# A change to a kernel

A Trainium2 kernel in raw Bass. Each change is traced through the code before it is run; then its result is given, and at the end why.

## The inputs

From the reference program:

~~~python
D_MODEL = 1024
BATCH = 1
SEQ = 512
DEPTH = 2
N_A_LAYERS = DEPTH // 2
N_B_LAYERS = DEPTH - N_A_LAYERS
Q_BLOCK = 128
NEG_INF = -1e30
NORM_EPS = 1e-6
NSA_HEADS = 16
NSA_GROUPS = 4
NSA_HPG = NSA_HEADS // NSA_GROUPS
NSA_DH = 64
CMP_BLOCK = 32
CMP_STRIDE = 16
CMP_HIDDEN = 256
SLC_BLOCK = 64
SLC_TOP = 16
WINDOW = 512
FORCE_SCORE = 1e4
NSA_IN_WIDTH = NSA_HEADS * NSA_DH + 6 * NSA_GROUPS * NSA_DH + 3 * NSA_HEADS
MLA_HEADS = 8
QK_NOPE = 128
QK_ROPE = 64
MLA_V = 128
Q_LORA = 384
KV_LORA = 256
ROPE_THETA = 10000.0
FFN_HIDDEN = -(-8 * D_MODEL // (3 * 256)) * 256
_gather_bg = jax.vmap(jax.vmap(lambda src, idx: src[idx]))
N_MIXERS = 2
N_GDN_LAYERS = (DEPTH + N_MIXERS - 1) // N_MIXERS
N_GLA_LAYERS = DEPTH // N_MIXERS
CHUNK = 64
CONV_K = 4
GDN_HEADS = 8
GDN_DK = 128
GDN_DV = 256
GDN_KEY = GDN_HEADS * GDN_DK
GDN_VAL = GDN_HEADS * GDN_DV
GDN_QKV = 2 * GDN_KEY + GDN_VAL
GDN_IN = GDN_QKV + GDN_VAL + 2 * GDN_HEADS
GLA_HEADS = 4
GLA_DK = 128
GLA_DV = 256
def setup_inputs(seed=0):
    out = dict(first_inputs(seed))
    for name, value in second_inputs(seed + 1).items():
        if name != "x":
            out[name + "_2"] = value
    return out
def setup_inputs(seed=0):
    import zlib
    import numpy as np
    out = dict(_drawn_inputs(seed))
    spreads = {}
    factors = {'a_attn_norm': 3.999,
     'a_q_norm': 8.0,
     'a_kcmp_norm': 8.0,
     'a_kslc_norm': 8.0,
     'a_kwin_norm': 8.0,
     'a_cmp_pos_k': 8.0,
     'a_cmp_pos_v': 5.612,
     'a_cmp_k_b1': 8.0,
     'a_cmp_v_b1': 8.0,
     'kv_norm': 8.0,
     'kv_c_norm': 8.0,
     'kv_k_norm': 8.0,
     'b_attn_norm': 8.0,
     'b_q_a_norm': 8.0,
     'b_q_norm': 8.0,
     'gdn_norm_w_2': 8.0,
     'gla_b_gk_2': 6.682,
     'gla_norm_w_2': 8.0}
    for name, (base, spread) in spreads.items():
        noise = np.random.default_rng([zlib.crc32(name.encode()), seed]).standard_normal(out[name].shape)
        drawn = base * np.exp(spread * noise) if base else spread * noise
        out[name] = jnp.asarray(drawn.astype(out[name].dtype))
    for name, factor in factors.items():
        out[name] = (out[name] * factor).astype(out[name].dtype)
    return out
~~~

## The kernel

This version passes the check below. Parts that the changes do not touch are left out, as marked.

~~~python
from contextlib import ExitStack
import numpy as np
import concourse.bass as bass
from concourse import mybir
P = 128
F32, F32R = mybir.dt.float32, mybir.dt.float32r
ALU = mybir.AluOpType
ACT = mybir.ActivationFunctionType
AX_X = mybir.AxisListType.X
T = 512
D = 1024
TT = T // P
# ... lines 13 to 25 left out
GDN_HEADS, GDN_DK, GDN_DV = 8, 128, 256
GLA_HEADS, GLA_DK, GLA_DV, GLA_RANK = 4, 128, 256, 16
NORM_EPS, LN_EPS, RMS_EPS, L2_EPS = 1e-6, 1e-5, 1e-6, 1e-6
# ... lines 29 to 48 left out
class Steps:
    def __init__(self, eng, sem):
        self.eng, self.sem, self.base, self.k, self.i, self.per = eng, sem, 0, 0, None, 0
    def begin(self, i, per, first=0):
        self.start = self.base + self.k
        self.base, self.k, self.i, self.per = self.start - first * per, 0, i, per
# ... lines 55 to 71 left out
def build_in(nc, io, ctx):
    def sb(name, *shape):
        return ctx.enter_context(nc.sbuf_tensor(name + "_sb", [P, *shape], F32))
    def sb_parts(name, *shape):
        with nc.sbuf_tensor(name + "_sb", [P, *shape], F32) as plain:
            pass
        return plain, ctx.enter_context(nc.sbuf_tensor(name + "_parts", [P, *shape], F32R))
    half = [""]
    sems = {}
    def S(name):
        if name not in sems:
            sems[name] = nc.alloc_semaphore(name + half[0])
        return sems[name]
    xT = sb("xT", DC, T)
    hT, h_hi = sb_parts("hT", DC, T)
    ring, lo_ring = zip(*[sb_parts(f"panel{s}", TILES, P) for s in range(SLOTS)])
    vec = sb("vec", NVEC)
    ident = sb("ident", P)
# ... lines 90 to 94 left out
    with nc.sbuf_tensor("arena_sb", [P, ARENA], F32) as arena:
        pass
    hi_ring = [ctx.enter_context(nc.sbuf_tensor(f"panel{s}_upper", [P, TILES, P], F32R)) for s in range(SLOTS)]
    h_lo = ctx.enter_context(nc.sbuf_tensor("h_lower", [P, DC, T], F32R))
    with nc.sbuf_tensor("late_sb", [P, ARENA - AFTER_SPLIT], F32) as late_plain:
        pass
    late_parts = ctx.enter_context(nc.sbuf_tensor("late_parts", [P, ARENA - AFTER_SPLIT], F32R))
    ps = ctx.enter_context(nc.psum_tensor("ps", [P, 8, 512], F32))
# ... lines 103 to 105 left out
    def take(*dims, parts=False):
        n = int(np.prod(dims))
        at = carved[0]
        carved[0] += n
        assert carved[0] <= arena.shape[1], carved[0]
        def shaped(flat):
            if len(dims) == 1:
                return flat
            if len(dims) == 2:
                return flat.rearrange("p (a b) -> p a b", a=dims[0])
            return flat.rearrange("p (a b c) -> p a b c", a=dims[0], b=dims[1])
        if parts:
            return tuple(shaped(part[:, at - AFTER_SPLIT:at - AFTER_SPLIT + n]) for part in (late_plain, late_parts))
        return shaped(arena[:, at:at + n])
# ... lines 120 to 145 left out
    mm = nc.tensor.matmul
    def high(out, src):
        return nc.vector.tensor_copy(out, src)
    def low(out, src, hi, engine=nc.vector):
        return engine.tensor_tensor(out, src, hi.bitcast(F32), ALU.subtract)
    def mm3(out, w, x, start, stop, skip_group_check=False):
        (w_hi, w_lo), (x_hi, x_lo) = w, x
        mm(out, w_hi, x_hi, start=start, stop=False, skip_group_check=skip_group_check)
        mm(out, w_hi, x_lo, start=False, stop=False, skip_group_check=skip_group_check)
        return mm(out, w_lo, x_hi, start=False, stop=stop, skip_group_check=skip_group_check)
    def split_panel(dve, link, slot, i=0):
# ... lines 157 to 162 left out
    def spread4(m, n=TT):
        return m.rearrange("p (a b) -> p a b", a=1).broadcast_to([P, n, P])
    def token_sums(out, squares):
        for t in range(TT):
            for e, sq in enumerate(squares):
                last = mm(out[:, t:t + 1], sq[:, t * P:(t + 1) * P], ones[0:sq.shape[0], 0:1], start=e == 0, stop=e == len(squares) - 1)
        return last
# ... lines 170 to 242 left out
        before = [u for u in range(w) if TURNS[u][2] == TURNS[w][2]]
# ... lines 244 to 275 left out
    def tok(t):
# ... lines 277 to 280 left out
        pair, rest = divmod(v, PAIR_STEPS)
# ... lines 282 to 327 left out
    def pe_nsa(pe):
# ... lines 329 to 333 left out
        w_hi, w_lo = parts_of(N_KC)
# ... lines 335 to 342 left out
        def unit(p, hb):
# ... lines 344 to 346 left out
            w_hi, w_lo = parts_of(p)
# ... lines 348 to 504 left out
        def values(v):
            pair, pieces = pair_step(v)
            bank = 6 + pair % 2
# ... lines 508 to 577 left out
    def act_nsa(act):
        def upper_x(c):
            act.wait_ge(S(f"x{c}_landed"), 16)
            nc.scalar.activation(h_hi[:, c, :], xT[:, c, :], ACT.Copy, scale=V("a_attn_norm", c)).then_inc(S("n_x_upper"), 1)
            nc.scalar.activation(n_squares[:, c, :], xT[:, c, :], ACT.Square).then_inc(S("n_x_square"), 1)
# ... lines 583 to 593 left out
        def square(p, hb):
# ... lines 595 to 598 left out
            nc.scalar.activation(n_sqs[hb], ps[:, N_BANK[p] + hb, :], ACT.Square).then_inc(S("n_sq"), 1)
# ... lines 600 to 687 left out
        nc.scalar.activation(n_sqs[1][:, 0:DH], ps[:, 4, PIECE:PIECE + DH], ACT.Square, accum_out=kc_sum).then_inc(S("n_kcmp_summed"), 1)
# ... lines 689 to 717 left out
        def upper_o(pair):
            act.wait_ge(S("n_valued"), (pair + 1) * PAIR_STEPS)
            nc.scalar.copy(h_hi[:, pair, :], ps[:, 6 + pair % 2, :]).then_inc(S("n_o_upper"), 1)
# ... lines 721 to 745 left out
    def dve_nsa(dve, link):
# ... lines 747 to 952 left out
        def lower_o(pair):
            dve.wait_ge(S("n_o_upper"), pair + 1)
            low(h_lo[:, pair, :], ps[:, 6 + pair % 2, :], h_hi[:, pair, :]).then_inc(S("n_o_split"), 1)
# ... lines 956 to 1136 left out
    def act_ffn_start(act, f, gain):
        for c in range(DC):
# ... lines 1139 to 1142 left out
            nc.scalar.activation(ffn_square[c % 2] if c else ffn_total, xT[:, c, :], ACT.Square).then_inc(S("ffn_squared"), 1)
# ... lines 1144 to 1168 left out
    def pe_ffn(pe, f):
        x_hi, x_lo = ffn_x[f]
        def plain(b):
            slot = gu_slot(f, b)
            w_hi, w_lo = split_ready(pe, slot, b // 3)
# ... lines 1174 to 1184 left out
        def product(b, name, x, bank, begins):
            _, w_lo, w_hi = weights(f, name, b)
# ... lines 1187 to 1278 left out
    def act_ffn(act, f):
# ... lines 1280 to 1295 left out
        def silu(b):
# ... lines 1297 to 1300 left out
            nc.scalar.activation(ffn_silu[b % 2], ffn_silu[b % 2], ACT.Silu).then_inc(S("ffn_silu"), 1)
# ... lines 1302 to 1348 left out
    def dve_ffn(dve, link, f, ahead=False):
# ... lines 1350 to 1607 left out
        pair, t = divmod(v, TT)
# ... lines 1609 to 1625 left out
    def pe_mla(pe):
# ... lines 1627 to 1629 left out
        def latent(k):
# ... lines 1631 to 1634 left out
            w_hi, w_lo = parts_of(p)
# ... lines 1636 to 1660 left out
        def unit(n):
# ... lines 1662 to 1666 left out
            w_hi, w_lo = parts_of(p)
# ... lines 1668 to 1797 left out
    def act_mla(act):
# ... lines 1799 to 1805 left out
        def upper_x(c):
            act.wait_ge(S("ffn_added"), after("ffn0", "added", c + 1))
            nc.scalar.copy(h_hi[:, c, :], xT[:, c, :]).then_inc(S("m_x_upper"), 1)
# ... lines 1809 to 1821 left out
        for t in range(TT):
            act.wait_ge(S("m_kv_turned"), t + 1)
            nc.scalar.copy(h_hi[:, QLC:QLC + KVC, tokens(t)], ps[:, 2 * t + 1, 0:KV_LORA].rearrange("p (c n) -> p c n", c=KVC)).then_inc(S("m_kv_upper"), 1)
        def upper_q(t):
            act.wait_ge(S("m_q_turned"), t + 1)
            nc.scalar.copy(h_hi[:, 0:QLC, tokens(t)], ps[:, 2 * t, 0:LQ].rearrange("p (c n) -> p c n", c=QLC)).then_inc(S("m_q_upper"), 1)
        upper_q(0)
        act.wait_ge(S("m_zkv_out"), TT)
        for t in range(TT):
            nc.scalar.activation(m_sqs[t // 2][:, t % 2 * KV_LORA:(t % 2 + 1) * KV_LORA], zst[:, t, LQ:LQ + KV_LORA], ACT.Square, accum_out=z_sum[:, t:t + 1]).then_inc(S("m_z_summed"), 1)
        act.wait_ge(S("m_lat_var"), 1)
        nc.scalar.activation(lat_std[:, :, :], lat_std[:, :, :], ACT.Sqrt).then_inc(S("m_lat_std"), 1)
        def square(n, e):
# ... lines 1835 to 1837 left out
            nc.scalar.activation(m_sqs[e % 2], ps[:, 2 * (n % TT) + 1, :], ACT.Square).then_inc(S("m_sq"), 1)
# ... lines 1839 to 1860 left out
        for n in range(V_FIRST, QR_FIRST):
# ... lines 1862 to 1871 left out
            if b == 3:
                if t:
                    act.wait_ge(S("m_zq_summed"), t)
                nc.scalar.activation(m_sqs[0][:, 0:LQ], zst[:, t, 0:LQ], ACT.Square, accum_out=zq_sum[:, t:t + 1]).then_inc(S("m_zq_summed"), 1)
# ... lines 1876 to 1928 left out
    def dve_mla_tail(dve, link):
# ... lines 1930 to 1936 left out
        def lower_x(c):
            dve.wait_ge(S("m_x_upper"), c + 1)
            low(h_lo[:, c, :], xT[:, c, :], h_hi[:, c, :]).then_inc(S("m_x_split"), 1)
        return lower, lower_x
    def dve_mla(dve, link, lower):
# ... lines 1942 to 1959 left out
        for t in range(TT):
            dve.wait_ge(S("m_kv_upper"), t + 1)
            low(h_lo[:, QLC:QLC + KVC, tokens(t)], ps[:, 2 * t + 1, 0:KV_LORA].rearrange("p (c n) -> p c n", c=KVC), h_hi[:, QLC:QLC + KVC, tokens(t)])\
                .then_inc(S("m_kv_split"), 1)
        def lower_q(t):
            dve.wait_ge(S("m_q_upper"), t + 1)
            low(h_lo[:, 0:QLC, tokens(t)], ps[:, 2 * t, 0:LQ].rearrange("p (c n) -> p c n", c=QLC), h_hi[:, 0:QLC, tokens(t)]).then_inc(S("m_q_split"), 1)
# ... lines 1967 to 1974 left out
        nc.vector.tensor_reduce(pe_sum[:, :], pe_sq[:, :, :], AX_X, ALU.add)
# ... lines 1976 to 1988 left out
        def squares_of(e, out, heads):
            dve.wait_ge(S("m_sq"), e + 1)
            return nc.vector.tensor_reduce(out, m_sqs[e % 2].rearrange("p (h d) -> p h d", h=heads), AX_X, ALU.add)
# ... lines 1992 to 2138 left out
    GH = GDN_HEADS
    LEVELS = 7
    NCOL = 5
    VC = GDN_DV // P
# ... lines 2143 to 2150 left out
    ba = take(TT, 2 * GH)
    z_a, z_n, z_e, z_l, exp_a = take(TT, GH), take(TT, GH), take(TT, GH), take(TT, GH), take(GH)
    hcol = take(NCOL, TT)
# ... lines 2154 to 2160 stand in the diff
    n_diag = var[:, :].rearrange("p (t c) -> p t c", t=TT)
    gqd = take(T)
    decay, decayT, row_decay = take(TT, P), take(TT, P), take(T)
    tri_g = row_decay.rearrange("p (t c) -> p t c", t=TT)
    kbeg, kdec = take(TT, P), take(TT, P)
    vb = take(TT, GDN_DV)
    A, U = take(TT, P), take(TT, P)
# ... lines 2168 to 2170 left out
    nwT = take(TT, P)
    vnew = [take(GDN_DV) for _ in range(2)]
    state = take(GDN_DV)
# ... lines 2174 to 2179 stand in the diff
    def col(kind, t):
        return hcol[:, kind, t:t + 1]
    def half_cols(t):
        return slice(t * HALF, (t + 1) * HALF)
    BETA, GC, KDEC, LAST, G = range(NCOL)
    YT_BANK = (7, 0)
    def o_tile(t, last=False):
        if last:
            return ps[:, (4, 5, 7, 0)[t], 0:GDN_DV]
# ... lines 2189 to 2194 stand in the diff
    def sp_gdn_early(sp):
        gdn_projections(sp, 0)
        sp.dma_start(arena[:, gdn_first:gdn_first + n_gdn_const], io["c_gdn"]).then_inc(S("gdn_const_landed"), 16)
        sp.dma_start(ba_w[:, :, :], io["gdn_ba_w"]).then_inc(S("gdn_const_landed"), 16)
        sp.wait_ge(S("gdn_const_landed"), 32)
    def act_gdn_early(act):
        for c in range(DC):
            act.wait_ge(S("ffn_added"), after("ffn1", "added", c + 1))
            nc.scalar.copy(h_hi[:, c, :], xT[:, c, :]).then_inc(S("g_x_upper"), 1)
    def dve_gdn_early(dve):
        for c in range(DC + 1):
            if c < DC:
                dve_ffn_add(dve, "ffn1", c)
            if c:
                dve.wait_ge(S("g_x_upper"), c)
                low(h_lo[:, c - 1, :], xT[:, c - 1, :], h_hi[:, c - 1, :]).then_inc(S("ffn_x_split"), 1)
    def pe_gdn_early(pe):
        w_hi, w_lo = split_ready(pe, 1, 0)
        pe.wait_ge(S("ffn_added"), after("ffn1", "added", PROJ_BANK + 1))
        for k in range(DC - 1):
            pe.wait_ge(S("ffn_x_split"), after("ffn1", "x_split", DC + k + 1))
            mm3(ps[:, PROJ_BANK, :], (w_hi[:, k, :], w_lo[:, k, :]), (h_hi[:, k, :], h_lo[:, k, :]), k == 0, False)
# ... lines 2217 to 2224 left out
    def pe_gdn(pe):
# ... lines 2226 to 2237 left out
        def project(h, c, k0, k1, first=False, gated=False):
            slot, bank = c // 2 + 1, PROJ_BANK + c % 2
            if k0 == 0:
                if gated and c < 2:
                    pe.wait_ge(S("g_gate"), c + 1)
                elif c < 2 and not first:
                    pe.wait_ge(S("g_added"), (h - 1) * DC + DC - 1 + c)
                if c >= 2:
                    pe.wait_ge(S("g_conv"), h * 4 + c - 1)
            w_hi, w_lo = split_ready(pe, slot, h) if k0 == 0 and c % 2 == 0 else (hi_ring[slot], lo_ring[slot])
            for k in range(k0, k1):
                last = mm3(ps[:, bank, :], (w_hi[:, c % 2 * DC + k, :], w_lo[:, c % 2 * DC + k, :]), (h_hi[:, k, :], h_lo[:, k, :]),
# ... lines 2250 to 2252 left out
        def project_gate(h, t, k0=0, k1=DC):
            pair = t // 2
            if t % 2 == 0 and k0 == 0:
                pe.wait_ge(S("g_conv"), h * 4 + 3 + pair)
            if t == 0 and k0 == 0:
                split_ready(pe, 3, h)
# ... lines 2259 to 2272 stand in the diff
        def output_side(n, a):
            cols = slice(a * 2 * P, (a + 1) * 2 * P)
            w_hi, w_lo = split_ready(pe, GOUT, GH - 1) if n == 0 and a == 0 else (hi_ring[GOUT], lo_ring[GOUT])
# ... lines 2276 to 2279 left out
            for e in range(VC):
                pe.wait_ge(S("g_ysplit"), (GH - 1) * VC + a * VC + e + 1)
                last = mm3(ps[:, PROJ_BANK + n, cols], (w_hi[:, e * DC + n, :], w_lo[:, e * DC + n, :]), (y_hi[:, e, cols], y_lo[:, e, cols]),
                           e == 0, e == VC - 1)
            if a:
                last.then_inc(S("g_out"), 1)
        def output(p, n0, n1):
            w_hi, w_lo = split_ready(pe, GOUT, p) if n0 == 0 else (hi_ring[GOUT], lo_ring[GOUT])
            for n in range(n0, n1):
                if n >= 2:
                    pe.wait_ge(S("g_added"), DC + p * DC + n - 1)
                else:
                    pe.wait_ge(S("g_gate"), (p + 1) * VC + n + 1)
                for e in range(VC):
                    pe.wait_ge(S("g_ysplit"), p * VC + e + 1)
                    last = mm3(ps[:, PROJ_BANK + n % 2, :], (w_hi[:, e * DC + n, :], w_lo[:, e * DC + n, :]), (y_hi[:, e, :], y_lo[:, e, :]),
                               e == 0, e == VC - 1)
                last.then_inc(used[GOUT] if n == DC - 1 else S("g_out"), 1)
        def chain(i, p, h):
# ... lines 2299 to 2320 left out
            def turn_v():
                pe.wait_ge(S("g_silu"), i * 4 + 4)
                for t in range(TT):
                    for c in range(VC):
# ... lines 2325 to 2335 stand in the diff
                last = nc.tensor.transpose(ps[:, 7, t * P:(t + 1) * P], conv[1][:, t * P:(t + 1) * P], ident[:])
            last.then_inc(S("g_kt"), 1)
            for t in range(TT):
                tok = slice(t * P, (t + 1) * P)
                last = mm(ps[:, 0, tok], conv[1][:, tok], conv[0][:, tok], start=True, stop=True)
# ... lines 2341 to 2345 left out
            for t in range(TT):
                for r in halves:
                    last = mm(ps[r, 6, half_cols(t)], Qh[r, t, :], ident[r, r], start=True, stop=True)
            last.then_inc(S("g_m0T"), 1)
# ... lines 2350 to 2355 stand in the diff
                for t in range(TT):
                    for r in halves:
                        last = mm(ps[r, AU_BANK(l), half_cols(t)], A[r, t, r], Uh[r, t, :], start=True, stop=True)
                last.then_inc(S("g_au"), 1)
                if l > 1:
                    for t in range(TT):
                        for r in halves:
                            last = mm(ps[r, 3, half_cols(t)], Uh[r, t, :], ident[r, r], start=True, stop=True)
# ... lines 2364 to 2383 left out
            for t in range(TT):
                last = mm(ps[first, 7, half_cols(t)], A[second, t, first], U[second, t, second], start=True, stop=True)
            last.then_inc(S("g_au"), 1)
            for t in range(TT):
                last = nc.tensor.transpose(ps[first, 3, half_cols(t)], U[first, t, first], ident[first, first])
# ... lines 2389 to 2393 left out
            for t in range(TT):
                last = mm(ps[first, 0, half_cols(t)], Xh[first, t, :], Qh[first, t, :], start=True, stop=True)
# ... lines 2396 to 2402 stand in the diff
            last.then_inc(S("g_wT"), 1)
            pe.wait_ge(S("g_vb"), i + 1)
            for t in range(TT):
                bank = 3 if t % 2 == 0 else 6
                tok = slice(t * P, (t + 1) * P)
                last = mm(ps[:, bank, 0:GDN_DV], U[:, t, :], vb[:, t, :], start=True, stop=t == 0)
# ... lines 2409 to 2411 left out
                if t:
                    pe.wait_ge(S("g_state"), i * (TT - 1) + t)
                    last = mm(ps[:, bank, 0:GDN_DV], nwT[:, t, :], state, start=False, stop=True)
                last.then_inc(S("g_v"), 1)
                if t:
                    if t >= 2:
                        pe.wait_ge(S("g_osum"), i * TT + t - 1)
# ... lines 2419 to 2429 stand in the diff
                project_gate(h, 1)
                row_decays(h)
            for t in range(TT):
                pe.wait_ge(S("g_yset"), i * TT + (t // 2 * 2 + 2 if h is None else t + 1))
                for e in range(VC):
                    last = nc.tensor.transpose(y_turned(e, t // 2)[:, t % 2 * P:(t % 2 + 1) * P] if h is None else ps[:, YT_BANK[e], t * P:(t + 1) * P],
                                               y[:, t, e * P:(e + 1) * P], ident[:])
# ... lines 2437 to 2441 left out
                project_gate(h, 3)
        project(0, 0, DC - 1, DC, first=True)
# ... lines 2444 to 2450 stand in the diff
        row_decays(0)
        chain(0, None, 1)
# ... lines 2453 to 2463 left out
    def act_gdn(act):
        def convolved(h, n):
            act.wait_ge(S("g_conv"), h * 4 + n + 1)
            nc.scalar.activation(conv[n], conv[n], ACT.Silu).then_inc(S("g_silu"), 1)
        def gate(h, pair):
            if pair:
# ... lines 2470 to 2476 stand in the diff
        def scale_x():
            for c in range(DC):
# ... lines 2479 to 2488 stand in the diff
            nc.scalar.activation(decay[:, :, :], decay[:, :, :], ACT.Exp, scale=-1.0).then_inc(S("g_decay"), 1)
            nc.scalar.activation(decayT[:, :, :], decayT[:, :, :], ACT.Exp).then_inc(S("g_decay"), 1)
            nc.scalar.activation(row_decay, ps[:, 6, :], ACT.Exp).then_inc(S("g_decay"), 1)
            nc.scalar.activation(hexp[:, :, :], hlog[:, 0:2, :], ACT.Exp).then_inc(S("g_decay"), 1)
        def chain(i, h, first=False):
# ... lines 2494 to 2503 left out
            for t in range(TT):
                at = (t % 2) * GDN_DV
                last = nc.scalar.activation(vb[:, t, :], ps[:, 4 + t // 2, at:at + GDN_DV], ACT.Copy, scale=col(BETA, t))
# ... lines 2507 to 2529 left out
                act_out_means(act, GOUT)
            act.wait_ge(S("g_wT"), i + 1)
# ... lines 2532 to 2538 stand in the diff
                act.wait_ge(S("g_ovar"), i + a + 1)
                nc.scalar.activation(o_rs[:, 2 * a:2 * a + 2], o_rs[:, 2 * a:2 * a + 2], ACT.Sqrt).then_inc(S("g_ostd"), 1)
            def y_upper(a):
                act.wait_ge(S("g_yT"), i + a + 1)
                for e in range(VC):
                    nc.scalar.activation(y_hi[:, e, a * 2 * P:(a + 1) * 2 * P], y_turned(e, a), ACT.Copy, scale=V("gdn_norm", e)).then_inc(S("g_yupper"), 1)
            for t in range(TT):
                act.wait_ge(S("g_o"), i * TT + t + 1)
# ... lines 2547 to 2552 stand in the diff
                y_upper(1)
                nc.scalar.activation(ln_b0_scaled, V("ln_b0", 0, DC), ACT.Copy, scale=DEEP_ALPHA).then_inc(S("ln0_bias_scaled"), 1)
# ... lines 2555 to 2560 left out
            for e in range(VC):
# ... lines 2562 to 2573 left out
        norms(0)
        act.wait_ge(S("g_cum_cols"), 1)
        nc.scalar.activation(col_all(LAST), ps[:, 7, 0:TT * GH].rearrange("p (t h) -> p t h", t=TT), ACT.Exp).then_inc(S("g_col_exp"), 1)
        nc.scalar.activation(col_all(BETA), ba[:, :, 0:GH], ACT.Sigmoid).then_inc(S("g_col_exp"), 1)
# ... lines 2578 to 2584 left out
    def dve_gdn(dve, link):
# ... lines 2586 to 2595 left out
        def conv_taps(h):
            if not isinstance(h, int) or h:
                dve.wait_ge(S("g_conv"), h * 4)
            link(nc.vector.tensor_copy(hconv[:, :, :].rearrange("p a b -> p (a b)"), vec[:, bass.ds(h * 16 + VEC["conv"][0], 16)]))
        def convolve(h, n):
# ... lines 2601 to 2604 left out
            src = ps[:, PROJ_BANK + n % 2, :]
            link(nc.vector.tensor_scalar(conv[n], src, hconv[:, n, 3:4], None, ALU.mult))
            for back in range(1, 4):
                last = nc.vector.scalar_tensor_tensor(conv[n][:, back:T], src[:, 0:T - back], hconv[:, n, 3 - back:4 - back], conv[n][:, back:T], ALU.mult, ALU.add)
                if back < 3:
                    link(last)
            last.then_inc(S("g_conv"), 1)
        def columns_of(h):
# ... lines 2613 to 2619 left out
            for t in range(TT):
                last = nc.vector.scalar_tensor_tensor(tri_g[:, t, :], triu, col(G, t), n_diag[:, t, :], ALU.mult, ALU.add)
            last.then_inc(S("g_tri"), 1)
        def output_eps(h):
            nc.vector.scalar_tensor_tensor(o_eps, g_rs[:, 0:TT], RMS_EPS * GDN_DK, g_rs[:, TT:2 * TT], ALU.mult, ALU.mult).then_inc(S("g_oeps"), 1)
        def log_decays(h):
            dve.wait_ge(S("g_cols"), h + 1)
            dve.wait_ge(S("g_rows"), h + 1)
            for t in range(TT):
                tok = slice(t * P, (t + 1) * P)
# ... lines 2630 to 2638 stand in the diff
        first, second = halves
        def add(p, n):
            if n == DC - 1:
# ... lines 2642 to 2644 left out
            nc.vector.tensor_tensor(xT[:, n, :], xT[:, n, :], ps[:, PROJ_BANK + n % 2, :], ALU.add).then_inc(S("g_added"), 1)
        def chain(i, p, h):
# ... lines 2647 to 2656 left out
            def out_var(a):
# ... lines 2658 to 2660 left out
                nc.vector.scalar_tensor_tensor(o_rs[:, t], o_ss[:, t], 1.0 / GDN_DV, o_eps[:, t], ALU.mult, ALU.add).then_inc(S("g_ovar"), 1)
            def out_y(a):
                dve.wait_ge(S("g_ostd"), i + a + 1)
                link(nc.vector.reciprocal(o_rs[:, 2 * a:2 * a + 2], o_rs[:, 2 * a:2 * a + 2]))
                for t in (2 * a, 2 * a + 1):
                    nc.vector.scalar_tensor_tensor(y[:, t, :], o_tile(t, True), o_rs[:, t:t + 1], gate_s[:, t, :], ALU.mult, ALU.mult).then_inc(S("g_yset"), 1)
            def out_split(a):
                cols = slice(a * 2 * P, (a + 1) * 2 * P)
                for e in range(VC):
                    dve.wait_ge(S("g_yupper"), i * VC + a * VC + e + 1)
                    nc.vector.scalar_tensor_tensor(y_lo[:, e, cols], y_turned(e, a), V("gdn_norm", e), y_hi[:, e, cols].bitcast(F32), ALU.mult, ALU.subtract)                        .then_inc(S("g_ysplit"), 1)
            def between(l):
                if l == 2:
                    dve.wait_ge(S("g_decay"), i * 4 + 3)
                    nc.vector.tensor_tensor(gqd, conv[0], row_decay, ALU.mult).then_inc(S("g_qd"), 1)
                if h is not None:
# ... lines 2677 to 2680 left out
                    if l < 4:
                        lower(l, h)
                    if l == 5:
# ... lines 2684 to 2693 stand in the diff
            last.then_inc(S("g_q0"), 1)
            dve.wait_ge(S("g_q0"), i + 1)
            nc.vector.tensor_tensor(Xh[:, :, :], over_tiles(eye_halves), Qh[:, :, :], ALU.subtract)
            dve.wait_ge(S("g_qkT"), i + 1)
            dve.wait_ge(S("g_decay"), i * 4 + 4)
            nc.vector.tensor_tensor(hbeg, hcol[:, BETA, :], hexp[:, 0, :], ALU.mult).then_inc(S("g_beg"), 1)
            nc.vector.tensor_tensor(qk[:, :, :], by_tile(0), decayT[:, :, :], ALU.mult).then_inc(S("g_qk_done"), 1)
# ... lines 2701 to 2706 left out
            for l in range(1, LEVELS):
# ... lines 2708 to 2721 left out
                last.then_inc(S("g_inv"), 1)
                adds(2 * l)
                if l < LEVELS - 1:
# ... lines 2725 to 2731 stand in the diff
                if t == 2 and h is None:
                    out_var(0)
                if t < TT - 1:
                    dve.wait_ge(S("g_sk"), i * (TT - 1) + t + 1)
                    if t == 0:
                        last = nc.vector.tensor_copy(state, ps[:, 0, 0:GDN_DV])
# ... lines 2738 to 2743 stand in the diff
                    centre(3 + t)
                    if t == 0:
# ... lines 2746 to 2760 left out
            nc.vector.scalar_tensor_tensor(o_rs, o_ss, 1.0 / GDN_DV, o_eps, ALU.mult, ALU.add).then_inc(S("g_ovar"), 1)
            dve.wait_ge(S("g_ostd"), i + 1)
            link(nc.vector.reciprocal(o_rs, o_rs))
            for t in range(TT):
                nc.vector.scalar_tensor_tensor(y[:, t, :], o_tile(t), o_rs[:, t:t + 1], gate_s[:, t, :], ALU.mult, ALU.mult).then_inc(S("g_yset"), 1)
            output_eps(h)
            log_decays(h)
            for e in range(VC):
                dve.wait_ge(S("g_yupper"), i * VC + e + 1)
# ... lines 2770 to 2783 left out
        link(nc.vector.scalar_tensor_tensor(z_n[:, :, :], z_a[:, :, :], 0.0, z_l[:, :, :], ALU.max, ALU.add))
        dve.wait_ge(S("g_ze"), 2)
# ... lines 2786 to 2805 stand in the diff
        for n in range(DC):
            dve.wait_ge(S("ln_centred"), n + 1)
# ... lines 2808 to 2810 left out
    diag_hi, diag_lo, ones_parts = h_lo[:, 0, :], h_lo[:, 1, :], h_lo[:, 2, 0:P]
    column_hi, column_lo = h_lo[:, 3, 0:TT], h_lo[:, 3, TT:2 * TT]
    def act_ln(act, j, bias, added, base, parts=None):
        for c in range(DC):
            act.wait_ge(S(added), base + c + 1)
            nc.scalar.activation(hT[:, c, :], xT[:, c, :], ACT.Square).then_inc(S("ln_squared"), 1)
# ... lines 2817 to 2819 left out
        for t in range(TT):
            last = nc.scalar.activation(diag_lo[:, t * P:(t + 1) * P], ident[:, :], ACT.Copy, scale=column_lo[:, t:t + 1].bitcast(F32))
        last.then_inc(S("ln_diag_lower"), 1)
        for c in range(DC):
            act.wait_ge(S("ln_scaled"), j * DC + c + 1)
            if parts:
                nc.scalar.activation(h_hi[:, c, :], xT[:, c, :], ACT.Identity, bias=V(bias, c)).then_inc(S(parts), 1)
            else:
                nc.scalar.activation(xT[:, c, :], xT[:, c, :], ACT.Identity, bias=V(bias, c)).then_inc(S("ln_done"), 1)
    def pe_ln_mean(pe, j, bank):
        pe.wait_ge(S("ln_total"), (j + 1) * (DC - 1))
        mm(ps[:, bank, :], mean_of[:], ln_total, start=True, stop=True).then_inc(S("ln_mean"), 1)
# ... lines 2832 to 2855 left out
    def dve_ln_centre(dve, j, bank, c):
        dve.wait_ge(S("ln_mean"), j + 1)
        nc.vector.tensor_tensor(xT[:, c, :], xT[:, c, :], ps[:, bank, :], ALU.subtract).then_inc(S("ln_centred"), 1)
# ... lines 2859 to 2872 left out
    def dve_ln(dve, link, j, gain, bias=None, parts=None, halves_of=None, meanwhile=None):
# ... lines 2874 to 2886 left out
        for c in range(DC + LAG):
            if c < DC:
                nc.vector.scalar_tensor_tensor(xT[:, c, :], xT[:, c, :], V(gain, c), ps[:, LN_SPREAD, :], ALU.mult, ALU.mult).then_inc(S("ln_scaled"), 1)
            if parts and c >= LAG:
                dve.wait_ge(S(parts), c - LAG + 1)
                nc.vector.scalar_tensor_tensor(h_lo[:, c - LAG, :], xT[:, c - LAG, :], V(bias, c - LAG), h_hi[:, c - LAG, :].bitcast(F32), ALU.add, ALU.subtract)\
# ... lines 2893 to 2896 left out
    LH = GLA_HEADS
# ... lines 2898 to 2926 left out
    l_yhi, l_ylo = [take(VC, T, parts=True)[1] for _ in range(2)]
# ... lines 2928 to 2961 left out
    def pe_gla(pe):
        def gate_logits():
            pe.wait_ge(S("l_low_split"), 3)
            r = slice(0, GLA_RANK)
            for t in range(TT):
                last = mm3(ps[:, 3 + t, :], (lowT_hi[r, l_tok(t)], lowT_lo[r, l_tok(t)]), (up_hi[r, :], up_lo[r, :]), True, True)
            last.then_inc(S("l_logits"), 1)
        def project_first():
            w_hi, w_lo = split_ready(pe, 1, 0)
            def low_rank(k):
                last = mm3(ps[0:GLA_RANK, 7, :], (low_hi[:, k, :], low_lo[:, k, :]), (h_hi[:, k, :], h_lo[:, k, :]), k == 0, k == DC - 1)
# ... lines 2973 to 2975 left out
            for k in range(DC):
# ... lines 2977 to 2981 left out
                for c in range(2):
                    last = mm3(ps[:, PROJ_BANK + c, :], (w_hi[:, c * DC + k, :], w_lo[:, c * DC + k, :]), (h_hi[:, k, :], h_lo[:, k, :]), k == 0, k == DC - 1)
                    if k == DC - 1:
                        last.then_inc(used[1] if c else S("l_proj"), 1)
        def project(h, c, k0, k1):
# ... lines 2987 to 2991 left out
            w_hi, w_lo = split_ready(pe, 1, h) if k0 == 0 and c == 0 else (hi_ring[1], lo_ring[1])
            for k in range(k0, k1):
                last = mm3(ps[:, PROJ_BANK + c, :], (w_hi[:, c * DC + k, :], w_lo[:, c * DC + k, :]), (h_hi[:, k, :], h_lo[:, k, :]), k == 0, k == DC - 1)
            if k1 == DC:
                last.then_inc(used[1] if c else S("l_proj"), 1)
        def by_tokens(slot, h, t, bank=PROJ_BANK, k0=0, k1=DC):
            w_hi, w_lo = [w[:, :, :].rearrange("p (k c) n -> p k (c n)", k=DC) for w in (hi_ring[slot], lo_ring[slot])]
            if t == 0:
                split_ready(pe, slot, h)
            for k in range(k0, k1):
                last = mm3(ps[:, bank + t // 2, t % 2 * GLA_DV:(t % 2 + 1) * GLA_DV], (h_hi[:, k, l_tok(t)], h_lo[:, k, l_tok(t)]),
                           (w_hi[:, k, :], w_lo[:, k, :]), k == 0, k == DC - 1)
# ... lines 3004 to 3025 left out
        def output_side(n, a):
            cols = slice(a * 2 * P, (a + 1) * 2 * P)
            w_hi, w_lo = split_ready(pe, *out_panel(LH - 1)) if n == 0 and a == 0 else (hi_ring[out_panel(LH - 1)[0]], lo_ring[out_panel(LH - 1)[0]])
            if a == 0:
                pe.wait_ge(S("l_added"), (LH - 1) * DC - 1 + n)
            for e in range(VC):
                pe.wait_ge(S("l_ysplit"), (LH - 1) * VC + a * VC + e + 1)
                last = mm3(ps[:, PROJ_BANK + n, cols], (w_hi[:, e * DC + n, :], w_lo[:, e * DC + n, :]), (l_yhi[:, e, cols], l_ylo[:, e, cols]),
                           e == 0, e == VC - 1)
            if a:
                last.then_inc(S("l_out"), 1)
        def output(p, n0, n1):
            slot, at = out_panel(p)
            w_hi, w_lo = split_ready(pe, slot, at) if n0 == 0 else (hi_ring[slot], lo_ring[slot])
            for n in range(n0, n1):
# ... lines 3041 to 3044 left out
                else:
                    pe.wait_ge(S("l_gate"), (p + 1) * VC + n + 1)
                for e in range(VC):
                    pe.wait_ge(S("l_ysplit"), p * VC + e + 1)
                    last = mm3(ps[:, PROJ_BANK + n % 2, :], (w_hi[:, e * DC + n, :], w_lo[:, e * DC + n, :]), (l_yhi[:, e, :], l_ylo[:, e, :]),
                               e == 0, e == VC - 1)
                last.then_inc(used[slot] if n == DC - 1 else S("l_out"), 1)
        def chain(i, p, h):
# ... lines 3053 to 3071 left out
            for l in range(LEVELS):
# ... lines 3073 to 3076 left out
                z, bank = l_z[l % 2], 0 if l % 2 else 3
# ... lines 3078 to 3146 left out
    def act_gla(act):
        def save_q(h, first=False):
# ... lines 3149 to 3151 left out
            nc.scalar.activation(l_qn, ps[:, PROJ_BANK, :], ACT.Copy, scale=GLA_DK ** -0.5).then_inc(S("l_qk"), 1)
        def save_k(h):
            panel_done(act, act_panels, 1, h)
            nc.scalar.copy(l_kn, ps[:, PROJ_BANK + 1, :]).then_inc(S("l_qk"), 1)
# ... lines 3156 to 3166 left out
        def save_v(h, pair):
# ... lines 3168 to 3171 left out
            nc.scalar.copy(l_v[:, 2 * pair:2 * pair + 2, :], ps[:, PROJ_BANK + pair, :].rearrange("p (t e) -> p t e", t=2)).then_inc(S("l_v"), 1)
        def gate(h, pair, function=ACT.Silu, bank=PROJ_BANK):
# ... lines 3174 to 3177 left out
            nc.scalar.activation(l_gate[:, 2 * pair:2 * pair + 2, :], ps[:, bank + pair, :].rearrange("p (t e) -> p t e", t=2), function).then_inc(S("l_gate"), 1)
# ... lines 3179 to 3189 left out
        def chain(i, h):
            first = i == 0
            for l in range(2, LEVELS):
                level_exp(i, l)
                if first:
# ... lines 3195 to 3204 left out
                    if l == 6:
# ... lines 3206 to 3208 left out
                        nc.scalar.activation(l_gate[:, :, :], l_gate[:, :, :], ACT.Silu).then_inc(S("l_gate0"), 1)
# ... lines 3210 to 3235 left out
            for t in range(TT):
                act.wait_ge(S("l_o"), i * TT + t + 1)
                nc.scalar.activation(l_y[:, t, :], last_out(t) if h is None else l_out(t), ACT.Square, accum_out=l_ss[:, t:t + 1]).then_inc(S("l_osum"), 1)
# ... lines 3239 to 3286 left out
    def dve_gla(dve, link):
# ... lines 3288 to 3322 left out
        def add(p, n):
# ... lines 3324 to 3327 left out
            nc.vector.tensor_tensor(xT[:, n, :], xT[:, n, :], ps[:, PROJ_BANK + n % 2, :], ALU.add).then_inc(S("l_added"), 1)
# ... lines 3329 to 3333 left out
        def chain(i, p, h):
# ... lines 3335 to 3377 left out
            def out_split(a):
                cols = slice(a * 2 * P, (a + 1) * 2 * P)
                for e in range(VC):
                    dve.wait_ge(S("l_yupper"), i * VC + a * VC + e + 1)
# ... lines 3382 to 3440 left out
            for e in range(VC):
                dve.wait_ge(S("l_yupper"), i * VC + e + 1)
# ... lines 3443 to 3469 left out
    with nc.Block() as block:
# ... lines 3471 to 3478 left out
        def _(act):
            act.dma_start(vec[:, :], io["vec"]).then_inc(S("vec_landed"), 16)
            act.dma_start(ident[:, :], io["c_ident"]).then_inc(S("const_landed"), 16)
# ... lines 3482 to 3588 left out
    before = p[:, None] <= p[None, :]
# ... lines 3590 to 3602 left out
def pack(a):
# ... lines 3604 to 3647 left out
    conv = a["gdn_conv_w_2"][0].reshape(4, 32, P).transpose(2, 1, 0)
    conv = np.concatenate([conv[:, [h, 8 + h, 16 + 2 * h, 17 + 2 * h]].reshape(P, 16) for h in range(GDN_HEADS)], 1)
# ... lines 3650 to 3689 left out
~~~

## The check

Each version is built for the chip and then run in the instruction-level simulator with its race detector on. The run must end, and the outputs must be finite and agree with the reference within bounds. A version can fail by a data race, a semaphore race, a deadlock, NaN or inf, wrong values, a read of memory that it has not written, or a refusal by the build. The simulator fills memory that was never written with NaN and refuses most reads of bytes that still belong to an earlier tile.

## Change 1, to the kernel above

~~~diff
--- before.py
+++ after.py
@@ -2154,7 +2154,7 @@
     hconv = take(4, 4)
     conv = [take(T) for _ in range(4)]
     gate_s = take(TT, GDN_DV)
-    g_sq = take(2, T)
+    q_sq, k_diag = take(T), take(TT, P)
     g_rs, g_n2, g_nh = take(2 * TT), take(TT), take(TT)
     hlog, hexp, hbeg = take(3, TT), take(2, TT), take(TT)
     o_ss, o_eps, o_rs = take(TT), take(TT), take(TT)
@@ -2174,6 +2174,7 @@
     y = take(TT, GDN_DV)
     y_hi, y_lo = [take(VC, T, parts=True)[1] for _ in range(2)]
     PROJ_BANK = 1
+    KK_BANK, GATE1_BANK = PROJ_BANK + 1, 3
     GDN_MEAN_BANK = PROJ_BANK + 1
     AU_BANK = lambda l: 3 if l == 1 else 7
     GOUT = 0
@@ -2189,6 +2190,8 @@
         return ps[:, 4 + t % 2, t // 2 * GDN_DV:(t // 2 + 1) * GDN_DV]
     def y_turned(e, a):
         return ps[:, ((4, 5), (3, 6))[a][e], 0:2 * P]
+    def gate_bank(h, pair):
+        return PROJ_BANK + pair if isinstance(h, int) and h == 0 or pair == 0 else GATE1_BANK
     def gdn_projections(sp, h):
         for s in range(3):
             load_panel(sp, s + 1, io["gdn_w"][bass.ds(h * 3 + s, 1), :, :].rearrange("a p n -> p (a n)"), TILES, h)
@@ -2259,14 +2262,21 @@
             w_hi, w_lo = [w[:, :, :].rearrange("p (k c) n -> p k (c n)", k=DC) for w in (hi_ring[3], lo_ring[3])]
             tok = slice(t * P, (t + 1) * P)
             for k in range(k0, k1):
-                last = mm3(ps[:, PROJ_BANK + pair, t % 2 * GDN_DV:(t % 2 + 1) * GDN_DV], (h_hi[:, k, tok], h_lo[:, k, tok]), (w_hi[:, k, :], w_lo[:, k, :]),
+                last = mm3(ps[:, gate_bank(h, pair), t % 2 * GDN_DV:(t % 2 + 1) * GDN_DV], (h_hi[:, k, tok], h_lo[:, k, tok]), (w_hi[:, k, :], w_lo[:, k, :]),
                            k == 0, k == DC - 1)
             if t % 2 and k1 == DC:
                 last.then_inc(used[3] if pair else S("g_projg"), 1)
-        def qk_sums(h):
-            pe.wait_ge(S("g_sq"), h * 2 + 2)
-            token_sums(ps[:, 4, 0:TT], [g_sq[:, 0, :]])
-            token_sums(ps[:, 4, TT:2 * TT], [g_sq[:, 1, :]]).then_inc(S("g_ss"), 1)
+        def q_sums(h):
+            pe.wait_ge(S("g_sq"), h + 1)
+            token_sums(ps[:, 4, 0:TT], [q_sq]).then_inc(S("g_ss"), 1)
+        def key_products(h, bank):
+            pe.wait_ge(S("g_silu"), h * 4 + 2)
+            if bank == KK_BANK:
+                pe.wait_ge(S("g_conv"), h * 4 + 4)
+            for t in range(TT):
+                tok = slice(t * P, (t + 1) * P)
+                last = mm(ps[:, bank, tok], conv[1][:, tok], conv[1][:, tok], start=True, stop=True)
+            last.then_inc(S("g_kk"), 1)
         def row_decays(h):
             pe.wait_ge(S("g_tri"), h + 1)
             mm(ps[:, 6, :], ones[:], tri_g.rearrange("p a b -> p (a b)"), start=True, stop=True).then_inc(S("g_rows"), 1)
@@ -2325,11 +2335,6 @@
                         at = (t % 2) * GDN_DV + c * P
                         last = nc.tensor.transpose(ps[:, 4 + t // 2, at:at + P], conv[2 + c][:, t * P:(t + 1) * P], ident[:])
                 last.then_inc(S("g_vt"), 1)
-            pe.wait_ge(S("g_silu"), i * 4 + 2)
-            for t in range(TT):
-                tok = slice(t * P, (t + 1) * P)
-                last = mm(ps[:, 3, tok], conv[1][:, tok], conv[1][:, tok], start=True, stop=True)
-            last.then_inc(S("g_kk"), 1)
             if p is not None:
                 pe.wait_ge(S("g_ysplit"), p * VC + VC)
             for t in range(TT):
@@ -2350,6 +2355,8 @@
             first_fill(1)
             for l in range(1, LEVELS - 1):
                 pe.wait_ge(S("g_inv"), i * LEVELS + l)
+                if l == 1 and h is None:
+                    pe.wait_ge(S("g_gate"), (i + 1) * VC)
                 if l == 2:
                     pe.wait_ge(S("g_kbeg"), i + 1)
                 pe.sem_inc(S("waited_apart"))
@@ -2396,7 +2403,7 @@
             last.then_inc(S("g_step"), 1)
             if h is not None:
                 pe.wait_ge(S("g_vb"), i + 1)
-                qk_sums(h)
+                q_sums(h)
             pe.wait_ge(S("g_inv"), i * LEVELS + LEVELS)
             for t in range(TT):
                 last = mm(ps[:, 7, t * P:(t + 1) * P], kbeg[:, t, :], U[:, t, :], start=True, stop=True)
@@ -2419,11 +2426,13 @@
                     mm(o_tile(t, h is None), gqd[:, tok], state, start=True, stop=False)
                 if h is not None:
                     project_gate(h, 0, t and 2 + t, 3 + t)
+                    if t == 0:
+                        key_products(h, KK_BANK)
                 pe.wait_ge(S("g_vnew"), i * TT + t + 1)
                 if t < TT - 1:
                     mm(ps[:, 0, 0:GDN_DV], kdec[:, t, :], vnew[t % 2], start=True, stop=True).then_inc(S("g_sk"), 1)
                 if t == 0 and h is not None:
-                    pe.wait_ge(S("g_var"), h + 1)
+                    pe.wait_ge(S("g_var"), h * 2 + 1)
                 mm(o_tile(t, h is None), qk[:, t, :], vnew[t % 2], start=t == 0, stop=True).then_inc(S("g_o"), 1)
             if h is not None:
                 project_gate(h, 0, 6, DC)
@@ -2444,7 +2453,8 @@
         project(0, 1, 0, DC, first=True)
         beta_alpha()
         project(0, 2, 0, DC // 2, first=True)
-        qk_sums(0)
+        q_sums(0)
+        key_products(0, 3)
         cumulate()
         project(0, 2, DC // 2, DC, first=True)
         project(0, 3, 0, DC, first=True)
@@ -2470,7 +2480,7 @@
                 panel_done(act, act_panels, 3, h)
             else:
                 act.wait_ge(S("g_projg"), h + 1)
-            nc.scalar.activation(gate_s[:, 2 * pair:2 * pair + 2, :], ps[:, PROJ_BANK + pair, :].rearrange("p (t e) -> p t e", t=2), ACT.Silu).then_inc(S("g_gate"), 1)
+            nc.scalar.activation(gate_s[:, 2 * pair:2 * pair + 2, :], ps[:, gate_bank(h, pair), :].rearrange("p (t e) -> p t e", t=2), ACT.Silu).then_inc(S("g_gate"), 1)
         def upper(slot, h):
             act.wait_ge(landed[slot], (h + act_panels.done[slot] + 1) * 16)
             nc.scalar.copy(flat2(hi_ring[slot][:, :, :]), flat2(ring[slot][:, :, :])).then_inc(S(f"g_high{slot}"), 1)
@@ -2479,10 +2489,9 @@
                 nc.scalar.activation(xT[:, c, :], xT[:, c, :], ACT.Copy, scale=DEEP_ALPHA).then_inc(S("g_xscaled"), 1)
         def squares(h):
             act.wait_ge(S("g_silu"), h * 4 + 2)
-            for n in range(2):
-                nc.scalar.activation(g_sq[:, n, :], conv[n], ACT.Square).then_inc(S("g_sq"), 1)
+            nc.scalar.activation(q_sq, conv[0], ACT.Square).then_inc(S("g_sq"), 1)
         def norms(h):
-            act.wait_ge(S("g_var"), h + 1)
+            act.wait_ge(S("g_var"), h * 2 + 2)
             nc.scalar.activation(g_n2, g_rs[:, TT:2 * TT], ACT.Ln).then_inc(S("g_ln"), 1)
         def decays(h):
             act.wait_ge(S("g_diff"), h + 1)
@@ -2532,7 +2541,6 @@
             nc.scalar.activation(nwT[:, :, :], ps[:, 7, :].rearrange("p (t c) -> p t c", t=TT), ACT.Copy, scale=-1.0).then_inc(S("g_nw"), 1)
             if h is not None:
                 convolved(h, 3)
-                norms(h)
             else:
                 act_out_upper(act, 0, GOUT, "g_out_upper")
             def root(a):
@@ -2547,6 +2555,8 @@
                 nc.scalar.activation(y[:, t, :], o_tile(t, h is None), ACT.Square, accum_out=o_ss[:, t:t + 1]).then_inc(S("g_osum"), 1)
                 if h is None and t == 1:
                     root(0)
+                if h is not None and t == 1:
+                    norms(h)
             if h is None:
                 y_upper(0)
                 root(1)
@@ -2630,9 +2640,15 @@
                 nc.vector.scalar_tensor_tensor(decay[:, t, :], ps[:, 6, tok], hlog[:, 0, t:t + 1], mask_up, ALU.subtract, ALU.add)
                 last = nc.vector.scalar_tensor_tensor(decayT[:, t, :], ps[:, 6, tok], hlog[:, 2, t:t + 1], mask_low, ALU.subtract, ALU.add)
             last.then_inc(S("g_diff"), 1)
-        def variances(h):
+        def q_variances(h):
             dve.wait_ge(S("g_ss"), h + 1)
-            nc.vector.tensor_scalar(g_rs, ps[:, 4, 0:2 * TT], L2_EPS, None, ALU.add).then_inc(S("g_var"), 1)
+            nc.vector.tensor_scalar(g_rs[:, 0:TT], ps[:, 4, 0:TT], L2_EPS, None, ALU.add).then_inc(S("g_var"), 1)
+        def key_diagonal(h, bank):
+            dve.wait_ge(S("g_kk"), h + 1)
+            link(nc.vector.tensor_tensor(k_diag, by_tile(bank), spread4(ident[:, :]), ALU.mult))
+        def k_variances(h):
+            link(nc.vector.tensor_reduce(g_rs[:, TT:2 * TT], k_diag, AX_X, ALU.add))
+            nc.vector.tensor_scalar(g_rs[:, TT:2 * TT], g_rs[:, TT:2 * TT], L2_EPS, None, ALU.add).then_inc(S("g_var"), 1)
         by_tile = lambda bank: ps[:, bank, :].rearrange("p (t c) -> p t c", t=TT)
         by_half = lambda bank: ps[:, bank, 0:TT * HALF].rearrange("p (t c) -> p t c", t=TT)
         over_tiles = lambda v: v.rearrange("p (a n) -> p a n", a=1).broadcast_to([P, TT, v.shape[1]])
@@ -2684,10 +2700,10 @@
                         lower(GOUT, i)
             if h is not None and p is not None:
                 conv_taps(h)
-            dve.wait_ge(S("g_kk"), i + 1)
+            kk_bank = 3 if p is None else KK_BANK
             dve.wait_ge(S("g_decay"), i * 4 + 1)
             for t in range(TT):
-                last = nc.vector.scalar_tensor_tensor(A[:, t, :], ps[:, 3, t * P:(t + 1) * P], col(BETA, t), decay[:, t, :], ALU.mult, ALU.mult)
+                last = nc.vector.scalar_tensor_tensor(A[:, t, :], ps[:, kk_bank, t * P:(t + 1) * P], col(BETA, t), decay[:, t, :], ALU.mult, ALU.mult)
             link(last)
             for r in halves:
                 last = nc.vector.tensor_tensor(Qh[r, :, :], A[r, :, r], over_tiles(level_mask[:, 0, :])[r, :, :], ALU.mult)
@@ -2725,7 +2741,7 @@
                     between(l)
             if h is not None:
                 convolve(h, 3)
-                variances(h)
+                q_variances(h)
             for t in range(TT):
                 dve.wait_ge(S("g_v"), i * TT + t + 1)
                 nc.vector.tensor_copy(vnew[t % 2], ps[:, 3 if t % 2 == 0 else 6, 0:GDN_DV]).then_inc(S("g_vnew"), 1)
@@ -2738,6 +2754,10 @@
                     else:
                         last = nc.vector.scalar_tensor_tensor(state, state, col(LAST, t), ps[:, 0, 0:GDN_DV], ALU.mult, ALU.add)
                     last.then_inc(S("g_state"), 1)
+                if h is not None and t == 0:
+                    key_diagonal(h, KK_BANK)
+                if h is not None and t == 1:
+                    k_variances(h)
                 if h is None and t < TT - 1:
                     if t == 1:
                         lower_out_quarter(0)
@@ -2786,20 +2806,22 @@
         nc.vector.scalar_tensor_tensor(z_e[:, :, :], z_n[:, :, :], -1.0, over_tiles(exp_a[:, :]), ALU.mult, ALU.mult).then_inc(S("g_g"), 1)
         dve.wait_ge(S("g_g"), 1)
         nc.vector.tensor_copy(col_all(G), z_e[:, :, :])
-        variances(0)
+        q_variances(0)
+        key_diagonal(0, 3)
+        k_variances(0)
         dve.wait_ge(S("g_cum"), 1)
         link(nc.vector.tensor_copy(col_all(GC), ps[:, 5, 0:TT * GH].rearrange("p (t h) -> p t h", t=TT)))
         nc.vector.tensor_tensor(col_all(KDEC), ps[:, 7, 0:TT * GH].rearrange("p (t h) -> p t h", t=TT), col_all(GC), ALU.subtract).then_inc(S("g_cum_cols"), 1)
         convolve(0, 2)
         dve.wait_ge(S("g_col_exp"), 2)
         columns_of(0)
-        dve.wait_ge(S("g_var"), 1)
+        dve.wait_ge(S("g_var"), 2)
         output_eps(0)
         log_decays(0)
         chain(0, None, 1)
         dve.wait_ge(S("g_xscaled"), DC)
         with dve.Fori(1, GH - 1) as i:
-            link.begin(i, 18, 1)
+            link.begin(i, 20, 1)
             chain(i, i - 1, i + 1)
         link.end(GH - 2)
         chain(GH - 1, GH - 2, None)
~~~

### Trace

1. Inventory in diff order.
 - `g_sq` (2x512) becomes `q_sq` (512) and `k_diag` (4x128).
 - `KK_BANK` = 2 and `GATE1_BANK` = 3 are new. `gate_bank` gives bank 1+pair for head 0, bank 1 for pair 0, and bank 3 for pair 1 of later heads.
 - `project_gate` and `gate` use `gate_bank`.
 - `qk_sums` splits into `q_sums` (bank 4, columns 0:4) and `key_products` (bank 3 for head 0, bank 2 otherwise).
 - The KK block and its `g_silu` wait leave the PE chain. A `g_gate` wait appears at l == 1 for `h is None`.
 - `g_var` now counts two per head, `g_sq` one per head.
 - `norms(h)` moves on ACT to after the square of t == 1.
 - DVE gains `key_diagonal` at t == 0 and `k_variances` at t == 1. It loses its `g_kk` wait before `A` and reads `kk_bank`. `link.begin` goes from 18 to 20.

2. Space and shapes. Old: 2*512 = 1024 words. New: 512 + 4*128 = 1024. The arena offsets after it do not move. `by_tile(bank)` is [P,4,128], `spread4(ident[:, :])` is [P,4,P], `k_diag` is [P,4,128]. Only one tensor input is in PSUM, as the Trainium skill's PSUM page requires of VectorE. The reduce gives [P,4] into `g_rs[:, TT:2 * TT]`. `by_tile` is a lambda assigned below the helper definitions but before any call, so the closure resolves.

3. Link count. Per loop trip, `key_diagonal` holds one link and `k_variances` one, each at a single t, so 18+2 = 20. Chain 0 runs before `begin`, whose `start` uses the actual `k`. The last chain has `h is None` and adds none. The count agrees.

4. Semaphore counts.
 - `g_sq`: head h waits h+1, and ACT gives one per head.
 - `g_ss`: one per head, wait h+1.
 - `g_var`: head 0 gives 1 (q) and 2 (k). Head 1 gives 3, 4. Head 7 gives 15, 16.
 - PE waits `h * 2 + 1`, which is 3 for head 1: the q read of bank 4 is finished before `o_tile(0)` gets written there. The k half no longer reads bank 4.
 - ACT `norms` waits `h * 2 + 2` = 4, after the key half.
 - `g_kk`: `key_products(0, 3)` gives 1, and chain i gives i+2. `key_diagonal(h)` waits h+1. The one incrementing engine for each is fixed.

5. Does removing DVE's `g_kk` wait before `A` expose anything? In chain i, `A` needs `g_kk` at i+1. DVE already waited for that in `key_diagonal(i, ...)`, in chain i-1 or in the prologue for i = 0. That wait covers it.

6. Can the moved instructions form a cycle? Take chain 0, h = 1. DVE does `convolve(1, 3)` (`g_conv` 8), then `q_variances`, which needs PE's `q_sums`. PE has issued those earlier and waits for nothing from the later loop. At t = 0 PE gives `g_v`, runs `project_gate(1, 0, 0, 3)`, then `key_products`, waiting `g_silu` 6 and `g_conv` 8. DVE has passed convolve 3, and the two silus precede `squares`. PE then waits `g_vnew` 1, gives `g_sk`. DVE makes `state`, then `key_diagonal` waits `g_kk` 2, already on its way. At t = 1 DVE makes vnew, state, then `k_variances`. ACT's `norms` after square 1 waits `g_var` 4, and nothing DVE needs up to there comes from ACT's later work. PE at t = 3 waits `g_osum` of 2, which ACT has given before `norms`. No cycle in the printed lines. Where `columns_of(h)` sits is left out; it would stall if it stood at t = 0 or earlier.

7. DVE's `output_eps(h)` reads both halves of `g_rs` with no printed wait of its own. Is the write of the key half complete for it? The Trainium skill says a same-engine read after write is not safe without a wait. DVE waits `g_ostd` first. ACT gives that after the loop, having passed `norms` with `g_var` 2h+2. So the order is transitive. For head 0 the wait is raised to 2 in `dve.wait_ge(S("g_var"), 2)`. Covered. For h ≥ 1, ACT's earlier `Ln` read is in the same chain, ahead of `k_variances` overwriting the key half for the next head.

8. Bank 2 before `key_products(h, 2)`. The last reader is `convolve(h, 3)`, closed by `g_conv` h*4+4. The gate of pair 1 for h ≥ 1 no longer lands there. For chain 0, gate(0,1) used bank 2, and projecting head 1 into it waits for `g_gate` 2 through `gated`, before `convolve(1, 1)`.

9. Bank 2 after it. It must survive from chain i-1 t = 0 to the `A` of chain i. `project_gate(h, 0..1)` is bank 1, `project_gate(h, 2..3)` bank 3, row decays bank 6, y transposes 7 and 0, `turn_v` 4 and 5, products 0. The danger is `output(p, ...)` with n = 1, which writes bank 2 and waits only `g_gate` and `g_ysplit`. Neither proves `A` was read. The printed `first_fill(1)` follows `g_m0T`, whose matmuls read `Qh`, made by DVE after `A`. The body of `first_fill` and lines 2341 to 2345 are left out, so whether n = 1 can start earlier is not shown.

10. Bank 3 for gate pair 1. Before: v at t = 2 wrote bank 3 and DVE copied it; PE waited `g_vnew` for t = 2 and t = 3 within the loop, while `project_gate(h, 2)` comes after `project_gate(h, 1)` past the loop. After: the next PE write is `AU_BANK(1)` = 3 at l = 1. With `h is None` the new wait, (7+1)*2 = 16, orders it after ACT's read. With h present, `output(p, 1)` waits (p+1)*2+2 = 2i+2, the same value, provided `first_fill` contains it before l = 1. In chain 0 the gate is in bank 2 and bank 3 holds KK, read by `A` before `g_inv` 1.

11. `gate_bank` with loop values. In the loop h is symbolic, so `isinstance(h, int)` is false and pair 1 gets bank 3. Chain 0 projects head 1 as the integer 1, also bank 3. ACT must name head 0 with the integer 0; its call is left out, and chain 0 passes integers.

12. Head 0's `key_products(0, 3)` is now earlier than before, ahead of `cumulate`. Old FFN data in bank 3 has been added: `g_silu` 2 needs DVE's convolve, which follows `dve_gdn_early`. Whether `beta_alpha` uses bank 3 is left out. `cumulate` results are in 5 and 7.

13. Values. The diagonal of K-transpose-K is the sum of squares of each key token, same fp32 quantity as before. `conv[1]` is the silu output for head h, closed by `g_silu` h*4+2. In the printed lines, writes to `conv[1]` resume only with the next head's convolve.

14. Weighing. Counts, links, space and waits agree in every printed place. The riskiest new access is DVE's `A` read of bank 2 against PE's `output(p, 1)`. In the printed order it is closed by the `g_m0T` matmuls reading `Qh` before `first_fill(1)`, with an unseen remainder. The `g_gate` wait added for just the case `h is None` suggests the other cases have theirs. The forecast is a pass, with a data race on bank 2 or 3 as the main alternative.

Verdict before the run: it passes the check (chance of passing: 77 in 100).

### Result

The version passed the check. It also gave the right result on a Trainium2 chip.

## Why change 1 passed

A near version failed with a data race:

~~~text
PsumBankConflict: PSUM bank conflict (core 0): PE WRITE(ps) and the earlier Activation READ(ps) both use PSUM bank 3, partitions 0-31, and nothing orders them: the earlier instruction is Activation instruction #1264 and engine PE is only synchronized with Activation instructions through #1263.
Prior Instruction I-15111 : ACT Activation wait:S[panel3_used]>=R[Activation_tmp_15108] out=[dt.float32@arena_sb_set+16204:[[34688, 128], [1, 512]]] in=[dt.float32@ps_set+1536:[[4096, 128], [1, 512]], 0, 1, 0] func=ActivationFunctionType.Silu  update:S[g_gate_second]++1
[cut]
~~~

From that version to this one:

~~~diff
--- before.py
+++ after.py
@@ -2356,4 +2356,6 @@
             for l in range(1, LEVELS - 1):
                 pe.wait_ge(S("g_inv"), i * LEVELS + l)
+                if l == 1 and h is None:
+                    pe.wait_ge(S("g_gate"), (i + 1) * VC)
                 if l == 2:
                     pe.wait_ge(S("g_kbeg"), i + 1)
~~~

The change moves pair 1 of the gate, for heads 1 to 7, to `GATE1_BANK` = 3. ACT's `gate` reads it there with Silu. In the last chain (i = 7, `h is None`), `AU_BANK(1)` is also 3, so at l == 1 PE writes `ps[r, AU_BANK(l), half_cols(t)]` over it. The wait on `g_inv` says nothing of ACT's gate read.

`pe.wait_ge(S("g_gate"), (i + 1) * VC)` closes this. It asks for (7+1)*2 = 16, and `g_gate` rises twice a head, so 16 is head 7's pair 1.

The near version lacks exactly this wait. Its message names a PE write against an ACT Silu read at `ps_set+1536` = 3*512, which is bank 3. The read ends in `g_gate_second++`, and PE is synchronized only one instruction short, #1263 against #1264. The printed part of the message gives no id for the PE write. The added wait stands before the l == 1 product, and with it the run passes, so the write is that product or a later one.

The deciding rule is the PSUM page's, and the message applies it: two engines on one bank and quadrant must be ordered by a semaphore. In the earlier kernel both gate pairs sat in banks 1 and 2, so the l == 1 write to bank 3 never met them.

The trace in hindsight. Step 10 decided it. It names the l = 1 write to bank 3 and ACT's gate read, and its count of 16 recomputes. Its 2i+2 for `output(p, 1)` is also right. 

Step 14 ranked bank 2 as the riskiest access, while the near run broke on bank 3, which it kept only as an alternative.

Steps 9 and 10 rested on the left-out body of `first_fill`. Steps 6, 11 and 12 left `columns_of`, the ACT call of `gate` and `beta_alpha` unseen. Step 14's "suggests the other cases have theirs" is a guess. The pass settles these doubts for the simulator, and the chip run gave the right result. The near version was not run on a chip as far as shown.

To carry over. When a result moves to another PSUM bank, list the next write to that bank in every chain, the last one included, and check for a wait on the engine that reads the moved result.
